# A change to a kernel

A Trainium2 kernel in raw Bass. Each change is traced through the code before it is run; then its result is given, and at the end why.

## The inputs

From the reference program:

~~~python
D_MODEL = 1024
BATCH = 1
SEQ = 256
DEPTH = 2
HEAD_DIM = 64
ROPE_THETA = 10000.0
NORM_EPS = 1e-6
Q_BLOCK = 128
NEG_INF = -1e30
NSA_Q_HEADS = 8
NSA_KV_HEADS = 2
NSA_GROUP = NSA_Q_HEADS // NSA_KV_HEADS
N_BRANCH = 3
CMP_LEN = 32
CMP_STRIDE = 16
CMP_HIDDEN = 256
SLC_LEN = 64
SLC_TOPN = 16
WIN_LEN = 512
FORCE_BONUS = 1e4
DIL_PAIRS = ((128, 1), (512, 4), (2048, 16))
DIL_N_GROUPS = len(DIL_PAIRS)
DIL_HEADS_PER_GROUP = 4
DIL_SLOT_HEADS = DIL_N_GROUPS * DIL_HEADS_PER_GROUP
DIL_MAX_WINDOW = max(w for w, _ in DIL_PAIRS)
SB_HEADS = D_MODEL // HEAD_DIM
D_FF = 2816
CONV_WIDTH = 3
NSA_Q_COLS = NSA_Q_HEADS * HEAD_DIM
NSA_KV_COLS = 2 * N_BRANCH * NSA_KV_HEADS * HEAD_DIM
NSA_GATE_COLS = NSA_Q_HEADS * N_BRANCH
DIL_COLS = 3 * DIL_SLOT_HEADS * HEAD_DIM
EVEN_IN = NSA_Q_COLS + NSA_KV_COLS + NSA_GATE_COLS + DIL_COLS
EVEN_OUT = NSA_Q_HEADS * HEAD_DIM + DIL_HEADS_PER_GROUP * HEAD_DIM
ODD_IN = 3 * SB_HEADS * HEAD_DIM
ODD_OUT = SB_HEADS * HEAD_DIM
def setup_inputs(seed: int = 0) -> dict:
    key = jax.random.key(seed)
    ks = jax.random.split(key, 13)
    n_even = (DEPTH + 1) // 2
    n_odd = DEPTH // 2
    f32 = jnp.float32
    def w(k, shape, fan_in):
        return jax.random.normal(k, shape, f32) * fan_in ** -0.5
    return {
        'x': jax.random.normal(ks[0], (BATCH, SEQ, D_MODEL), f32),
        'norm_g': 1.0 + 0.05 * jax.random.normal(ks[1], (DEPTH, 4, D_MODEL), f32),
        'even_w_in': w(ks[2], (n_even, D_MODEL, EVEN_IN), D_MODEL),
        'even_w_out': w(ks[3], (n_even, EVEN_OUT, D_MODEL), EVEN_OUT),
        'cmp_pe': 0.02 * jax.random.normal(ks[4], (n_even, 2, CMP_LEN, HEAD_DIM), f32),
        'cmp_w1': w(ks[5], (n_even, 2, CMP_LEN * HEAD_DIM, CMP_HIDDEN), CMP_LEN * HEAD_DIM),
        'cmp_w2': w(ks[6], (n_even, 2, CMP_HIDDEN, HEAD_DIM), CMP_HIDDEN),
        'odd_w_in': w(ks[7], (n_odd, D_MODEL, ODD_IN), D_MODEL),
        'odd_w_out': w(ks[8], (n_odd, ODD_OUT, D_MODEL), ODD_OUT),
        'ffn_w_up': w(ks[9], (DEPTH, D_MODEL, 2 * D_FF), D_MODEL),
        'ffn_conv_w': w(ks[10], (DEPTH, CONV_WIDTH, 2 * D_FF), CONV_WIDTH),
        'ffn_conv_b': 0.02 * jax.random.normal(ks[11], (DEPTH, 2 * D_FF), f32),
        'ffn_w_down': w(ks[12], (DEPTH, D_FF, D_MODEL), D_FF),
    }
def setup_inputs(seed=0):
    import zlib
    import numpy as np
    out = dict(_drawn_inputs(seed))
    spreads = {}
    factors = {}
    for name, (base, spread) in spreads.items():
        noise = np.random.default_rng([zlib.crc32(name.encode()), seed]).standard_normal(out[name].shape)
        drawn = base * np.exp(spread * noise) if base else spread * noise
        out[name] = jnp.asarray(drawn.astype(out[name].dtype))
    for name, factor in factors.items():
        out[name] = (out[name] * factor).astype(out[name].dtype)
    return out
~~~

## The kernel

This version passes the check below. Parts that the changes do not touch are left out, as marked.

~~~python
from contextlib import ExitStack
import numpy as np
import concourse.bass as bass
from concourse import mybir
F32 = mybir.dt.float32
F32R = mybir.dt.float32r
BF16 = mybir.dt.bfloat16
U32 = mybir.dt.uint32
ALU = mybir.AluOpType
ACT = mybir.ActivationFunctionType
AX = mybir.AxisListType
P = 128
SEQ = 256
TT = SEQ // P
D = 1024
KT = D // P
HD = 64
EPS = 1e-6
NEG = -1e30
NSA_HEADS = 8
NSA_G = 2
NSA_PER = NSA_HEADS // NSA_G
BRANCH = 3
CMP_LEN = 32
CMP_STRIDE = 16
NC = (SEQ - CMP_LEN) // CMP_STRIDE + 1
CPAD = 32
NCP = 16
CM = P // NCP
CMP_H = 256
CKT = CMP_LEN * HD // P
DIL = (1, 4, 16)
DIL_WINDOW = (128, 512, 2048)
NG = len(DIL)
SLOTS = 4
D_FF = 2816
FT = D_FF // P
TAPS = 3
SB_HEADS = 16
SCALE = HD ** -0.5
BLK = 512
UNIT = 4 * BLK
RING = 4
LOOK = 2
UP_CHUNKS = 2 * FT * P // BLK
EVEN_KT = (NSA_HEADS + SLOTS) * HD // P
STAGES = [("in0", 7 * 2 + 4), ("out0", 2 * EVEN_KT // 4), ("up0", UP_CHUNKS * 2), ("down0", 2 * FT // 4),
          ("in1", 6 * 2), ("out1", 2 * KT // 4), ("up1", UP_CHUNKS * 2), ("down1", 2 * FT // 4)]
FIRST_UNIT = {}
NUNITS = 0
for _name, _n in STAGES:
    FIRST_UNIT[_name] = NUNITS
    NUNITS += _n
TQ, TDQ, TDK, TSLC, TWIN = 0, 4, 10, 16, 17
V_KC, V_VC, V_SLC, V_WIN, V_DIL = 0, 128, 256, 384, 512
TABLES, LATE = 3, 6
def build(nc, x, weights, wgate, cmpw2, pe2, gpre, gpost, convw, rope, ropec, cmask, rows, masks, identf, tri,
          out):
    ctx = ExitStack()
    with ctx:
        def sem(name):
            return ctx.enter_context(nc.semaphore(name))
        def sb(name, shape, dt=F32, c=ctx):
            return c.enter_context(nc.sbuf_tensor(name, shape, dt))
        h = sb("h", [P, TT, D])
        xn = sb("xn", [P, TT, D])
        xhi = sb("xhi", [P, KT, SEQ], F32R)
        xlo = sb("xlo", [P, KT, SEQ], F32R)
        raw = sb("raw", [P, RING, UNIT])
        whi = sb("whi", [P, RING, UNIT], F32R)
        wlo = sb("wlo", [P, RING, UNIT], F32R)
        c_gpre = sb("c_gpre", [P, D])
        c_gpost = sb("c_gpost", [P, D])
# ... lines 74 to 103 left out
        b = a.enter_context(ExitStack())
        t12 = sb("t12", [P, 2, TT, BLK], F32, b)
        mask_f = t12[:, 0, :, :].rearrange("p t (m c) -> p (t m) c", c=SEQ)
        c_wg = sb("c_wg", [P, KT, NSA_HEADS * BRANCH], F32, b)
        x2 = sb("x2", [P, 4, P], F32, b)
        gatesT = x2[0:2 * CPAD, 0:2, :].rearrange("p k c -> p (k c)")
# ... lines 110 to 131 left out
        ps = ctx.enter_context(nc.psum_tensor("ps", [P, 8, BLK], F32))
# ... lines 133 to 137 left out
        out_done = sem("out_done")
        raw_in = [sem(f"raw_in{s}") for s in range(RING)]
        first_in = [sem(f"first_in{i}") for i in range(4)]
        first_hi, first_lo = sem("first_hi"), sem("first_lo")
        hi_done, lo_done, unit_used = sem("hi_done"), sem("lo_done"), sem("unit_used")
        half_set, mask_cast = sem("half_set"), sem("mask_cast")
        pre_sq, pre_ms, pre_rstd, pre_xn, pre_tr, pre_hi, pre_lo = (
            sem("pre_" + s) for s in ("sq", "ms", "rstd", "xn", "tr", "hi", "lo"))
        y_done = [sem(f"y_done{t}") for t in range(TT)]
        post_sq, post_ms, post_rstd, post_yg, post_h = (
# ... lines 148 to 165 left out
        sb_z, sb_absd, sb_exp1, sb_ln, sb_spd, sb_sph, sb_spl, sb_cum, sb_prob, sb_pv, sb_ohi, sb_olo = (
            sem("sb_" + s) for s in ("z", "absd", "exp1", "ln", "spd", "sph", "spl", "cum", "prob", "pv", "ohi", "olo"))
        up_tok, up_staged, up_turned, up_ident, up_tap1, up_free, up_gelu, up_hf, up_hi, up_lo = (
            sem("up_" + s) for s in ("tok", "staged", "turned", "ident", "tap1", "free", "gelu", "hf", "hi", "lo"))
        EVEN_STEPS = [("unit", 0, 0), ("unit", 0, 1), ("gate",), ("unit", 1, 0), ("gateT",), ("x2T",), ("unit", 1, 1),
# ... lines 171 to 175 left out
        ODD_STEPS = [("unit", c, half) for c in range(6) for half in range(2)]
        ODD_TILE = {1: 0, 2: SB_HEADS // 2, 3: 4, 4: SB_HEADS // 2 + 4}
        EVEN_ACT = 3
        EVEN_ROT = 5
        ITEMS = [("dil", j, t) for j in range(SLOTS) for t in range(TT)] + \
                [("nsa", i, t) for i in range(NSA_PER) for t in range(TT)]
        NI = len(ITEMS)
        TURNS = [n for n, (kind, j, t) in enumerate(ITEMS) if t == TT - 1 and (kind == "nsa" or j % 2)]
        PC_TURN, PC_VALUES = 2, (4, 6)
        SPLIT_AT = (14, 15, 16, 17)
        NP = SB_HEADS // 2
        def sb_bank(n):
            return 2 * ((n + 2) % 3)
        def s_half(n):
            return 4 * (n % 2)
        NSA0 = SLOTS // 2
        TILE_OF = [j // 2 if kind == "dil" else NSA0 + j for kind, j, _ in ITEMS]
        def turns_before(n):
            return sum(1 for m in TURNS if m < n)
        def wide_before(n):
            return sum(1 for m in range(n) if ITEMS[m][2])
        def ends(steps, first):
            u, found = first, {}
            for step in steps:
                if step[0] in ("unit", "cmp1"):
                    u += 1
                    if step[2] == 1:
                        found[step[:2]] = u
            return found
        EVEN_END, ODD_END = ends(EVEN_STEPS, FIRST_UNIT["in0"]), ends(ODD_STEPS, FIRST_UNIT["in1"])
        TILE_MAJOR = [(c, t) for t in range(TT) for c in range(2)]
        HALF_MAJOR = [(c, t) for c in range(2) for t in range(TT)]
        Y_ORDER = [TILE_MAJOR, HALF_MAJOR, HALF_MAJOR, HALF_MAJOR]
        Y_BANK = (0, 4, 2, 4)
        T_BANK = (4, 4, 0, 0)
        UP_BANK = (4, 6)
        HALVED = 2
        def uhalf(i):
            return slice(i * UNIT // 2, (i + 1) * UNIT // 2)
        def colhalf(c):
            return slice(c * BLK, (c + 1) * BLK)
        def maps_of(n):
            return NG if ITEMS[n][0] == "dil" else 4
        block = ctx.enter_context(nc.Block())
        @block.sync
        def _(sp):
            sp.dma_start(h[:, 0, :], x[0:P, :]).then_inc(x_in[0], 16)
            for u in range(HALVED):
                for i in range(2):
                    sp.dma_start(raw[:, u, uhalf(i)], weights[u, :, uhalf(i)]).then_inc(first_in[2 * u + i], 16)
            sp.dma_start(h[:, 1, :], x[P:2 * P, :]).then_inc(x_in[1], 16)
            for u in range(HALVED, RING):
                sp.dma_start(raw[:, u, :], weights[u]).then_inc(raw_in[u], 16)
            for signal, dst, src in ((wg_in, c_wg[:], wgate), (tables_in, mask_f, masks), (tables_in, c_rope[:], rope),
                                     (tables_in, c_pe2[:], pe2), (late_in, c_w2[:], cmpw2),
                                     (late_in, c_ropec[:], ropec), (late_in, c_cmask[:], cmask),
                                     (late_in, c_rows[:], rows), (late_in, c_tri[:], tri), (late_in, c_conv[:], convw)):
                sp.dma_start(dst, src).then_inc(signal, 16)
            rounds = (NUNITS - RING) // RING
            with sp.Fori(0, rounds) as i:
                for s in range(RING):
                    sp.wait_ge(lo_done, RING * i + (s + 1))
                    sp.dma_start(raw[:, s, :], weights[bass.ds(RING * i + (RING + s), 1)]
                                 .rearrange("u p n -> (u p) n")).then_inc(raw_in[s], 16)
            for u in range(RING + rounds * RING, NUNITS):
                sp.wait_ge(lo_done, u - RING + 1)
                sp.dma_start(raw[:, u % RING, :], weights[u]).then_inc(raw_in[u % RING], 16)
            for t in range(TT):
                for c in range(2):
                    sp.wait_ge(post_h, 2 * (3 * TT + t) + c + 1)
                    sp.dma_start(out[t * P:(t + 1) * P, colhalf(c)], h[:, t, colhalf(c)]).then_inc(out_done, 16)
            sp.wait_ge(out_done, 16 * 2 * TT)
        @block.scalar
        def _(act):
            def load_gain(dst, src, p, signal):
                act.dma_start(dst[:], src[p:p + 1, :].partition_broadcast(P)
                              .rearrange("p a n -> p (a n)")).then_inc(signal, 16)
# ... lines 253 to 255 left out
            def split(slot, at, wait_used):
                act.wait_ge(raw_in[slot], 16 * (at[1] - (1 if slot < HALVED else 0)))
                if wait_used:
                    act.wait_ge(unit_used, at[0] - (RING - 1))
                act.copy(whi[:, slot, :], raw[:, slot, :]).then_inc(hi_done, 1)
            def split_half(u, i):
                slot = u % RING
                if u < HALVED:
                    act.wait_ge(first_in[2 * u + i], 16)
                elif i == 0:
                    act.wait_ge(raw_in[slot], 16 * (u // RING + 1 - (1 if slot < HALVED else 0)))
                    act.wait_ge(unit_used, u - (RING - 1))
                act.copy(whi[:, slot, uhalf(i)], raw[:, slot, uhalf(i)]).then_inc(hi_done if i else first_hi, 1)
            def split_ahead(u):
                v = u + LOOK
                if v < NUNITS:
                    split(v % RING, (v, v // RING + 1), v >= RING)
            def squares(p, t):
                for c in range(2):
                    if p == 0:
                        act.wait_ge(x_in[t], 16)
                    else:
                        act.wait_ge(post_h, 2 * ((p - 1) * TT + t) + c + 1)
                    act.activation(xn[:, t, colhalf(c)], h[:, t, colhalf(c)], ACT.Square, scale=D ** -0.5,
                                   accum_out=meanh[:, 0, t, c:c + 1]).then_inc(pre_sq, 1)
            def pre(p):
                squares(p, 0)
                post_squares(p - 1, 1)
                pre_his(p, 0)
                squares(p, 1)
                pre_his(p, 1)
                if p < 3:
                    next_gpre(p)
                load_gain(c_gpost, gpost, p, gpost_in)
            def next_gpre(p):
                act.wait_ge(pre_xn, 2 * TT * (p + 1))
                load_gain(c_gpre, gpre, p + 1, gpre_in)
            def pre_his(p, t):
                for c in range(2):
                    act.wait_ge(pre_tr, 2 * (p * TT + t) + c + 1)
                    act.copy(xhi[:, 4 * c:4 * c + 4, t * P:(t + 1) * P],
                             ps[:, T_BANK[p] + 2 * t + c, :].rearrange("p (k c) -> p k c", c=P)).then_inc(pre_hi, 1)
            def post_squares(p, part):
                order = Y_ORDER[p]
                cut = 2 if p == 0 else 3
                for c, t in order[:cut] if part == 0 else order[cut:]:
                    act.wait_ge(y_done[t], 2 * p + c + 1)
                    act.activation(xn[:, t, colhalf(c)], ps[:, Y_BANK[p] + 2 * t + c, :], ACT.Square,
                                   scale=D ** -0.5, accum_out=meanh[:, 1, t, c:c + 1]).then_inc(post_sq, 1)
            def plain_stage(name, ahead=0):
                for u in range(FIRST_UNIT[name] + ahead, FIRST_UNIT[name] + dict(STAGES)[name]):
                    split_ahead(u)
            squares(0, 0)
            split_half(0, 0)
            pre_his(0, 0)
            split_half(0, 1)
            split_half(1, 0)
            split_half(1, 1)
            squares(0, 1)
            pre_his(0, 1)
            next_gpre(0)
            load_gain(c_gpost, gpost, 0, gpost_in)
            def it_probs(n):
                kind, _, t = ITEMS[n]
                s, w, o, v = n % 2, P * (t + 1), s_half(n), n % 4
                act.wait_ge(it_max, n + 1)
                if n >= 2:
                    act.wait_ge(it_turned, n - 1)
                if kind == "dil":
                    act.activation(probs[:, s, 0:NG * w].rearrange("p (m c) -> p m c", c=w),
                                   psh[:, o:o + NG, 0:w], ACT.Exp, bias=stat[:, v, 0:1],
                                   accum_out=stat[:, v, 4:5]).then_inc(it_exp, 1)
                else:
                    for m in range(4):
                        act.activation(probs[:, s, m * w:(m + 1) * w], psh[:, o + m, 0:w], ACT.Exp,
                                       bias=stat[:, v, m:m + 1], accum_out=stat[:, v, 4 + m:5 + m]).then_inc(it_exp, 1)
            def it_turned_out(n):
                k = min(BLK, maps_of(n) * (ITEMS[n][2] + 1) * P)
                act.wait_ge(it_turned, n + 1)
                if n >= 2:
                    act.wait_ge(it_pv, n - 1)
                act.copy(probsT[:, n % 2, 0:k], ps[:, 4, 0:k]).then_inc(it_pT0, 1)
            def it_hi(n):
                act.wait_ge(ot_turned, turns_before(n) + 1)
                act.copy(xhi[:, TILE_OF[n], :], ps[:, 6 + n % 2, SEQ:2 * SEQ]).then_inc(ot_hi, 1)
            u = FIRST_UNIT["in0"]
            for step in EVEN_STEPS:
                if step[0] in ("unit", "cmp1"):
# ... lines 344 to 349 left out
                elif step == ("unit", 0, 1):
                    act.wait_ge(unit_used, EVEN_END["unit", 0])
                    for t in range(TT):
                        src = ps[:, t, 0:4 * HD].rearrange("p (k d) -> p k d", d=HD).unsqueeze(2)
                        act.copy(xn[:, 0, t * BLK:(t + 1) * BLK].rearrange("p (k e d) -> p k e d", e=2, d=HD),
                                 src.to_broadcast([P, 4, 2, HD]))
                    act.copy(vbuf[:, :, V_SLC:BLK], ps[:, 0:2, V_SLC:BLK]).then_inc(in_free_act, 1)
                elif step == ("gate",):
                    act.wait_ge(gate_ready, 1)
# ... lines 359 to 371 left out
                elif step[0] == "turn":
                    c = step[1]
                    n = 2 if c == 5 else 4
                    act.wait_ge(turned, c)
                    act.copy(qkT[:, 4 * (c - 1):4 * (c - 1) + n, :], psh[:, 8:8 + n, :]).then_inc(turned_out, 1)
# ... lines 377 to 392 left out
            for n in range(NI + 2):
# ... lines 394 to 402 left out
                if n in SPLIT_AT:
                    k = SPLIT_AT.index(n)
                    split_half(FIRST_UNIT["out0"] + LOOK + k // 2, k % 2)
            plain_stage("out0", 2)
            post_squares(0, 0)
            def ffn(layer):
                pre(2 * layer + 1)
                act.wait_ge(late_in, 16 * LATE)
                act.preload_act_table_set("gelu_apprx_tanh_and_others")
                u0, k0 = FIRST_UNIT[f"up{layer}"], layer * UP_CHUNKS
                def identities(par, at, cofs):
                    act.wait_ge(unit_used, u0 + 2 + 2 * at)
                    for bank in range(2):
                        for m in (2 * bank, 2 * bank + 1):
                            act.activation(conv[:, par, m, :], psh[:, 4 * par + m, :], ACT.Identity,
                                           scale=c_conv[:, bass.ds(cofs + (4 * m + 2), 1)],
                                           bias=c_conv[:, bass.ds(cofs + (4 * m + 3), 1)]).then_inc(up_ident, 1)
                def gelu(par, at):
                    act.wait_ge(up_free, 1 + k0 + 1 + at)
                    act.activation(act_g[:, par], conv[:, par, 0:2, :], ACT.Gelu_apprx_tanh).then_inc(up_gelu, 1)
                def hidden_hi(par, at, tile):
                    act.wait_ge(up_hf, 1 + k0 + 1 + at)
                    act.copy(hid_hi[:, tile, :], hidf[:, par]).then_inc(up_hi, 1)
                split_ahead(u0)
                act.wait_ge(up_tok, layer + 1)
                act.copy(xn[:, 0, 0:BLK], ps[:, UP_BANK[layer], :]).then_inc(up_staged, 1)
                split_ahead(u0 + 1)
                act.wait_ge(unit_used, u0 + 2)
                act.copy(xn[:, 1, 0:BLK], ps[:, UP_BANK[layer] + 1, :]).then_inc(up_staged, 1)
                act.wait_ge(up_turned, layer + 1)
                identities(0, 0, layer * UP_CHUNKS * 16)
                with act.Fori(0, (UP_CHUNKS - 1) // 2) as i:
                    for j in range(2):
                        par = (1 + j) % 2
                        for half in range(2):
                            v = u0 + 2 + 2 * j + half + LOOK
                            split(v % RING, (4 * i + v, i + (v // RING + 1)), True)
                        gelu(1 - par, 2 * i + j)
                        if j == 0:
                            act.wait_ge(up_hf, 1 + k0 + 2 * i)
                        else:
                            act.wait_ge(up_hf, 1 + k0 + 2 * i + 1)
                        identities(par, 2 * i + (1 + j), (2 * i + (1 + j)) * 16 + layer * UP_CHUNKS * 16)
                        hidden_hi(1 - par, 2 * i + j, bass.ds(4 * i + 2 * j, 2))
                last = UP_CHUNKS - 1
                split_ahead(FIRST_UNIT[f"down{layer}"])
                gelu(last % 2, last)
                hidden_hi(last % 2, last, slice(2 * last, 2 * last + 2))
# ... lines 451 to 453 left out
            def sb_soft(n):
                s = n % 3
                act.wait_ge(sb_absd, n + 1)
                act.activation(sb_sp[:, s], sb_sp[:, s], ACT.Exp).then_inc(sb_exp1, 1)
                act.wait_ge(sb_exp1, n + 1)
                act.activation(sb_sp[:, s], sb_sp[:, s], ACT.Ln, bias=1.0).then_inc(sb_ln, 1)
            def sb_soft_hi(n):
                act.wait_ge(sb_spd, n + 1)
                if n >= 2:
                    act.wait_ge(sb_cum, 2 * (n - 1))
                act.copy(sb_sphi[:, n % 2], sb_sp[:, n % 3]).then_inc(sb_sph, 1)
            def sb_weights(n):
                if n >= 2:
                    act.wait_ge(sb_pv, n - 1)
                for hd in range(2):
                    act.wait_ge(sb_cum, 2 * n + hd + 1)
                    act.activation(sb_a[:, n % 2, hd], ps[:, sb_bank(n) + hd, 0:384], ACT.Exp).then_inc(sb_prob, 1)
            def sb_hi(n):
                act.wait_ge(sb_pv, n + 1)
                act.copy(xhi[:, n, :], ps[:, 6 + n % 2, 0:SEQ]).then_inc(sb_ohi, 1)
            pre(2)
            u = FIRST_UNIT["in1"]
            for step in ODD_STEPS:
                if step[0] == "unit":
# ... lines 478 to 482 left out
                    if step[2] == 1:
# ... lines 484 to 487 left out
                        if c in (0, 5):
                            act.wait_ge(unit_used, ODD_END["unit", c])
                            act.copy(vbuf[:, :, (c // 5) * BLK:(c // 5 + 1) * BLK],
                                     ps[:, 2 * (c % 2):2 * (c % 2) + 2, :]).then_inc(in_free_act, 1)
            for n in range(NP + 1):
# ... lines 493 to 505 left out
        def _(dve):
            def split(slot, at):
                dve.wait_ge(hi_done, at + 1)
                dve.tensor_tensor(wlo[:, slot, :], raw[:, slot, :], whi[:, slot, :].bitcast(F32),
                                  ALU.subtract).then_inc(lo_done, 1)
            def split_half(u, i):
                slot = u % RING
                before = u if u < HALVED else HALVED + u - (FIRST_UNIT["out0"] + LOOK)
                if i == 0:
                    dve.wait_ge(first_hi, before + 1)
                else:
                    dve.wait_ge(hi_done, u + 1)
                    dve.wait_ge(first_lo, before + 1)
                dve.tensor_tensor(wlo[:, slot, uhalf(i)], raw[:, slot, uhalf(i)], whi[:, slot, uhalf(i)].bitcast(F32),
                                  ALU.subtract).then_inc(lo_done if i else first_lo, 1)
            def split_ahead(u):
                v = u + LOOK
                if v < NUNITS:
                    split(v % RING, v)
            def pre_ms_of(p, t):
                dve.wait_ge(pre_sq, 2 * (p * TT + t + 1))
                dve.tensor_scalar(ms[:, 0, t:t + 1], meanh[:, 0, t, 0:1], meanh[:, 0, t, 1:2], EPS, ALU.add,
                                  ALU.add).then_inc(pre_ms, 1)
            def pre_normed(p, t):
                dve.wait_ge(gpre_in, 16 * (p + 1))
                dve.wait_ge(pre_rstd, p * TT + t + 1)
                for c in range(2):
                    dve.scalar_tensor_tensor(xn[:, t, colhalf(c)], h[:, t, colhalf(c)], rstd[:, 0, t:t + 1],
                                             c_gpre[:, colhalf(c)], ALU.mult, ALU.mult).then_inc(pre_xn, 1)
            def pre_los(p, t, halves=range(2)):
                tok = slice(t * P, (t + 1) * P)
                for c in halves:
                    dve.wait_ge(pre_hi, 2 * (p * TT + t) + c + 1)
                    dve.tensor_tensor(xlo[:, 4 * c:4 * c + 4, tok],
                                      ps[:, T_BANK[p] + 2 * t + c, :].rearrange("p (k c) -> p k c", c=P),
                                      xhi[:, 4 * c:4 * c + 4, tok].bitcast(F32), ALU.subtract).then_inc(pre_lo, 1)
            def post_gain(p, c, t):
                dve.wait_ge(post_sq, 4 * p + Y_ORDER[p].index((c, t)) + 1)
                dve.tensor_tensor(xn[:, t, colhalf(c)], ps[:, Y_BANK[p] + 2 * t + c, :], c_gpost[:, colhalf(c)],
                                  ALU.mult).then_inc(post_yg, 1)
            def post_ms_of(p, t):
                dve.wait_ge(post_sq, 4 * p + Y_ORDER[p].index((1, t)) + 1)
                dve.tensor_scalar(ms[:, 1, t:t + 1], meanh[:, 1, t, 0:1], meanh[:, 1, t, 1:2], EPS, ALU.add,
                                  ALU.add).then_inc(post_ms, 1)
            def post_residual(p, t):
                dve.wait_ge(post_yg, 2 * TT * p + (2 * t + 2 if Y_ORDER[p] is TILE_MAJOR else TT + t + 1))
                dve.wait_ge(post_rstd, TT * p + t + 1)
                for c in range(2):
                    dve.scalar_tensor_tensor(h[:, t, colhalf(c)], xn[:, t, colhalf(c)], rstd[:, 1, t:t + 1],
                                             h[:, t, colhalf(c)], ALU.mult, ALU.add).then_inc(post_h, 1)
            def junction(p):
                dve.wait_ge(gpost_in, 16 * (p + 1))
                post_gain(p, 0, 0)
                if Y_ORDER[p] is HALF_MAJOR:
                    post_gain(p, 0, 1)
                post_ms_of(p, 0)
                post_gain(p, 1, 0)
                post_residual(p, 0)
                if p < 3:
                    pre_ms_of(p + 1, 0)
                    pre_normed(p + 1, 0)
                if Y_ORDER[p] is TILE_MAJOR:
                    post_gain(p, 0, 1)
                post_ms_of(p, 1)
                if Y_ORDER[p] is HALF_MAJOR:
                    post_gain(p, 1, 1)
                if p < 3:
                    pre_los(p + 1, 0, (0,))
                if Y_ORDER[p] is TILE_MAJOR:
                    post_gain(p, 1, 1)
                if p < 3:
                    pre_los(p + 1, 0, (1,))
# ... lines 578 to 592 left out
            def rotate(c):
                bank = 2 * (c % 2)
                dve.wait_ge(unit_used, EVEN_END["unit", c])
                if c >= 2:
                    dve.wait_ge(staged, TT * (c - 1))
                parts = {1: [(0, 8, 0)], 2: [(0, 8, 0)], 3: [(0, 4, 0), (4, 8, 1)], 4: [(0, 8, 1)], 5: [(0, 4, 1)]}[c]
                for t in range(TT):
                    src = ps[:, bank + t, :].rearrange("p (h d) -> p h d", d=HD)
                    t1 = t12[:, 0, t, :].rearrange("p (h d) -> p h d", d=HD)
                    t2 = t12[:, 1, t, :].rearrange("p (h d) -> p h d", d=HD)
# ... lines 603 to 612 left out
                    ins.then_inc(rope_parts, 1)
            u = FIRST_UNIT["in0"]
            for step in EVEN_STEPS:
                if step[0] in ("unit", "cmp1"):
                    split_ahead(u)
                    u += 1
                if step == ("unit", 0, 0):
                    dve.wait_ge(wg_done, 1)
                    dve.tensor_tensor(wg_parts[:, :, CPAD:CPAD + NSA_HEADS * BRANCH], c_wg[:],
                                      wg_parts[:, :, 0:NSA_HEADS * BRANCH].bitcast(F32), ALU.subtract).then_inc(wg_done, 1)
                elif step[0] == "unit" and step[2] == 1 and 1 <= step[1] <= 5:
                    if step[1] == 1:
                        dve.wait_ge(tables_in, 16 * TABLES)
# ... lines 626 to 710 left out
            def it_maxima(n):
                kind, _, t = ITEMS[n]
                s, w, o, m = n % 4, P * (t + 1), s_half(n), maps_of(n)
                dve.wait_ge(it_scores, n + 1)
                if kind == "dil":
                    dve.tensor_reduce(stat[:, s, 0:1], psh[:, o:o + m, 0:w], AX.XY, ALU.max,
                                      negate=True).then_inc(it_max, 1)
                else:
                    dve.tensor_reduce(stat[:, s, 0:4], psh[:, o:o + 4, 0:w], AX.X, ALU.max,
                                      negate=True).then_inc(it_max, 1)
            def it_turned_out(n):
                if ITEMS[n][2] == 0:
                    return
                k = maps_of(n) * 2 * P
                dve.wait_ge(it_turned, n + 1)
                if n >= 2:
                    dve.wait_ge(it_pv, n - 1)
                dve.tensor_copy(probsT[:, n % 2, BLK:k], ps[:, 5, 0:k - BLK]).then_inc(it_pT1, 1)
            exps = [sum(1 if ITEMS[k][0] == "dil" else 4 for k in range(n + 1)) for n in range(NI)]
            done = {"coef": 0, "o": 0}
# ... lines 731 to 763 left out
            def it_lo(n):
                tile = TILE_OF[n]
                dve.wait_ge(ot_hi, turns_before(n) + 1)
                dve.tensor_tensor(xlo[:, tile, :], ps[:, 6 + n % 2, SEQ:2 * SEQ], xhi[:, tile, :].bitcast(F32),
                                  ALU.subtract).then_inc(ot_lo, 1)
# ... lines 769 to 771 left out
            for n in range(NI + 2):
# ... lines 773 to 779 left out
                elif n in PC_VALUES:
                    t = PC_VALUES.index(n)
                    dve.wait_ge(oc_ready, t + 1)
                    dve.tensor_copy(xn[:, t, NSA0 * P:NSA0 * P + BLK], ps[:, 5, :]).then_inc(oc_out, 1)
                if n - 2 in TURNS:
                    it_lo(n - 2)
# ... lines 786 to 790 left out
            def plain_stage(name, ahead=0):
                for u in range(FIRST_UNIT[name] + ahead, FIRST_UNIT[name] + dict(STAGES)[name]):
                    split_ahead(u)
            plain_stage("out0", 2)
            junction(0)
            def ffn(layer):
                u0, k0 = FIRST_UNIT[f"up{layer}"], layer * UP_CHUNKS
                def taps(par, at, cofs):
                    for bank in range(2):
                        dve.wait_ge(up_ident, 4 * (k0 + at) + 2 * (bank + 1))
                        for m in (2 * bank, 2 * bank + 1):
                            ins = dve.scalar_tensor_tensor(
# ... lines 803 to 805 left out
                    for bank in range(2):
                        dve.wait_ge(up_tap1, 2 * (k0 + at) + (bank + 1))
                        for m in (2 * bank, 2 * bank + 1):
                            ins = dve.scalar_tensor_tensor(
# ... lines 810 to 824 left out
            def sb_minus_abs(n):
                z = ps[:, sb_bank(n):sb_bank(n) + 2, 0:384].bitcast(U32)
                dve.wait_ge(sb_z, n + 1)
                if n >= 3:
                    dve.wait_ge(sb_spl, n - 2)
                dve.tensor_scalar(sb_sp[:, n % 3].bitcast(U32), z, 0x80000000, None, ALU.bitwise_or).then_inc(sb_absd, 1)
            def sb_softplus(n):
                sp = sb_sp[:, n % 3]
                dve.wait_ge(sb_ln, n + 1)
                dve.scalar_tensor_tensor(sp, ps[:, sb_bank(n):sb_bank(n) + 2, 0:384], 0.0, sp, ALU.max,
                                         ALU.add).then_inc(sb_spd, 1)
            def sb_softplus_lo(n):
                dve.wait_ge(sb_sph, n + 1)
                dve.tensor_tensor(sb_splo[:, n % 2], sb_sp[:, n % 3], sb_sphi[:, n % 2].bitcast(F32),
                                  ALU.subtract).then_inc(sb_spl, 1)
            def sb_lo(n):
                dve.wait_ge(sb_ohi, n + 1)
                dve.tensor_tensor(xlo[:, n, :], ps[:, 6 + n % 2, 0:SEQ], xhi[:, n, :].bitcast(F32),
                                  ALU.subtract).then_inc(sb_olo, 1)
            u = FIRST_UNIT["in1"]
            for step in ODD_STEPS:
                if step[0] == "unit":
# ... lines 847 to 852 left out
                    elif step == ("unit", 5, 1):
                        sb_softplus_lo(0)
                    if step[1] in ODD_TILE and step[2] == 1:
                        c = step[1]
                        dve.wait_ge(unit_used, ODD_END["unit", c])
                        b0 = 4 * (c % 2)
                        dve.tensor_scalar(qkT[:, ODD_TILE[c]:ODD_TILE[c] + 4, :], psh[:, b0:b0 + 4, :],
                                          SCALE if c % 2 else 1.0, None, ALU.mult).then_inc(turned_out, 1)
            for n in range(NP + 2):
                if n + 1 < NP:
# ... lines 863 to 875 left out
        def _(pool):
# ... lines 877 to 883 left out
            def power(p, which, t, ready, done):
                pool.wait_ge(ready, TT * p + t + 1)
                pool.tensor_tensor(rstd[:, which, t:t + 1], ms[:, which, t:t + 1], mhalf[:], ALU.pow).then_inc(done, 1)
# ... lines 887 to 898 left out
            for c in range(1, 6):
                n = 256 if c == 5 else 512
                for t in range(TT):
                    pool.wait_ge(rope_parts, TT * (c - 1) + t + 1)
                    if c == 2 and t == 0:
                        pool.wait_ge(x2_turned, 1)
                    if c >= 3 and t == 0:
                        pool.wait_ge(turned, c - 2)
                    pool.tensor_tensor(xn[:, c % 2, t * BLK:t * BLK + n], t12[:, 0, t, 0:n], t12[:, 1, t, 0:n],
                                       ALU.add).then_inc(staged, 1)
            def junction(p):
                for t in range(TT):
                    power(p, 1, t, post_ms, post_rstd)
                    if p < 3:
                        power(p + 1, 0, t, pre_ms, pre_rstd)
# ... lines 914 to 916 left out
                def hidden(par, at, tile):
                    pool.wait_ge(up_gelu, k0 + 1 + at)
                    pool.tensor_tensor(hidf[:, par], act_g[:, par], conv[:, par, 2:4, :], ALU.mult).then_inc(up_hf, 1)
                    pool.wait_ge(up_hi, k0 + 1 + at)
                    pool.tensor_tensor(hid_lo[:, tile, :], hidf[:, par], hid_hi[:, tile, :].bitcast(F32),
                                       ALU.subtract).then_inc(up_lo, 1)
# ... lines 923 to 935 left out
        def _(pe):
            def pre(p, t):
                for c in range(2):
                    pe.wait_ge(pre_xn, 2 * (p * TT + t) + c + 1)
                    for k in range(4 * c, 4 * c + 4):
                        ins = pe.transpose(psq[:, 4 * T_BANK[p] + 8 * t + k, :], xn[:, t, k * P:(k + 1) * P], c_identf[:])
                    ins.then_inc(pre_tr, 1)
            def three(out, s_hi, s_lo, m_hi, m_lo, start, stop, shared=False):
                pe.matmul(out, s_hi, m_hi, start=start, stop=False, skip_group_check=shared)
                pe.matmul(out, s_hi, m_lo, start=False, stop=False, skip_group_check=shared)
                return pe.matmul(out, s_lo, m_hi, start=False, stop=stop, skip_group_check=shared)
            def tile_block(slot, b, kt, ohi, olo, t, out, start, stop):
                cols, tok = slice(b * BLK, (b + 1) * BLK), slice(t * P, (t + 1) * P)
                return three(out, ohi[:, kt, tok], olo[:, kt, tok], whi[:, slot, cols], wlo[:, slot, cols], start, stop)
            def token_block(slot, b, kt, ohi, olo, banks, start, stop):
                for t in range(TT):
                    ins = tile_block(slot, b, kt, ohi, olo, t, ps[:, banks[t], :], start, stop)
                return ins
            def in_unit(u, bank, half):
                slot = u % RING
                pe.wait_ge(lo_done, u + 1)
                for b in range(4):
                    kt = 4 * half + b
                    ins = token_block(slot, b, kt, xhi, xlo, (bank, bank + 1), kt == 0, kt == KT - 1)
                ins.then_inc(unit_used, 1)
            def channel_blocks(slot, par, half):
                for m in range(4):
                    for b in range(4):
                        kt = 4 * half + b
                        cols = slice(b * BLK + m * P, b * BLK + (m + 1) * P)
                        ins = three(psh[:, 4 * par + m, :], whi[:, slot, cols], wlo[:, slot, cols],
                                    xhi[:, kt, :], xlo[:, kt, :], kt == 0 and m % 2 == 0, kt == KT - 1, True)
                ins.then_inc(unit_used, 1)
            def channel_unit(u, par, half):
                pe.wait_ge(lo_done, u + 1)
                channel_blocks(u % RING, par, half)
            def first_units(u0, p, bank=0, tile_ready=None):
                for t in range(TT):
                    for kt in range(KT):
                        u, b = u0 + kt // 4, kt % 4
                        if t == 0 and kt == KT - (2 if p == 0 else 1):
                            pre(p, 1)
                        if b == 0:
                            pe.wait_ge(pre_lo, 2 * (p * TT + t) + kt // 4 + 1)
                            if p > 0:
                                pe.wait_ge(lo_done, u + 1)
                            elif t == 0:
                                pe.wait_ge(first_lo, u + 1)
                        elif b == 2 and p == 0 and t == 0:
                            pe.wait_ge(lo_done, u + 1)
                        ins = tile_block(u % RING, b, kt, xhi, xlo, t, ps[:, bank + t, :], kt == 0, kt == KT - 1)
                        if t == TT - 1 and b == 3:
                            ins.then_inc(unit_used, 1)
                    if t == 0 and tile_ready is not None:
                        ins.then_inc(tile_ready, 1)
            def out_blocks(name, p, kts, ohi, olo, first, last, ready=None, tiles=range(TT)):
                u0, y0 = FIRST_UNIT[name], Y_BANK[p]
                for blk in range(first, last):
                    c, kt, u, b = blk // kts, blk % kts, u0 + blk // 4, blk % 4
                    if b == 0 or blk == first:
                        pe.wait_ge(lo_done, u + 1)
                    if ready is not None and c == 0:
                        ready(kt, tiles)
                    for t in tiles:
                        ins = tile_block(u % RING, b, kt, ohi, olo, t, ps[:, y0 + 2 * t + c, :], kt == 0, kt == kts - 1)
                        if kt == kts - 1:
                            ins.then_inc(y_done[t], 1)
                    if b == 3 and tiles[-1] == TT - 1:
                        if kt == kts - 1:
                            pe.wait_ge(y_done[TT - 1], 2 * p + c + 1)
                            pe.sem_inc(unit_used, 1)
                        else:
                            ins.then_inc(unit_used, 1)
            def out_proj(name, p, kts, ohi, olo, first, ready=None):
                tail = 2 * kts - 8
                out_blocks(name, p, kts, ohi, olo, first, tail, ready)
                for t in range(TT):
                    out_blocks(name, p, kts, ohi, olo, max(first, tail), 2 * kts, ready, (t,))
            pe.wait_ge(ident_in, 16)
            pre(0, 0)
            def it_qk(n):
                kind, j, t = ITEMS[n]
                o, w = s_half(n), P * (t + 1)
                tok = slice(t * P, (t + 1) * P)
                if n >= 2:
                    pe.wait_ge(it_exp, exps[n - 2])
                if n == 2 * SLOTS:
                    pe.wait_ge(turned_out, 5)
                if kind == "dil":
                    for g in range(NG):
                        hd = g * SLOTS + j
                        rows = slice(HD * (hd % 2), HD * (hd % 2) + HD)
                        pe.matmul(psh[:, o + g, 0:w], qkT[rows, TDQ + hd // 2, tok], qkT[rows, TDK + hd // 2, 0:w],
                                  start=g != 1, stop=False, skip_group_check=True)
                    msk = c_mask[:, 0:NG, :] if t else c_mask[:, 0:NG, P:SEQ]
                    pe.matmul(psh[:, o:o + 2, 0:w], c_identb[:], msk[:, 0:2, :], start=False, stop=True,
                              skip_group_check=True)
                    pe.matmul(psh[:, o + 2, 0:w], c_identb[:], msk[:, 2, :], start=False, stop=True,
                              skip_group_check=True).then_inc(it_scores, 1)
                    return
                for g in range(NSA_G):
                    rows = slice(g * HD, (g + 1) * HD)
# ... lines 1038 to 1044 left out
            def it_turn(n):
# ... lines 1046 to 1048 left out
                if n >= 1:
                    pe.wait_ge(it_pT0, n)
                if t and wide_before(n):
                    pe.wait_ge(it_pT1, wide_before(n))
                if n == PC_TURN + 1:
# ... lines 1054 to 1063 left out
            def compressed_turn():
                pe.wait_ge(it_pT1, wide_before(PC_TURN))
                pe.wait_ge(cs_step, 9)
                pe.wait_ge(vc_zero, 2)
                for t in range(TT):
                    ins = pe.transpose(psq[:, 20 + t, :], pcm[:, CM * t:CM * (t + 1), :].rearrange("p m n -> p (m n)"),
                                       c_identf[:])
                ins.then_inc(pc_turned, 1)
            def compressed_values(n):
                pe.wait_ge(it_pT1, wide_before(n))
                pe.wait_ge(pc_out, 1)
                pe.matmul(ps[:, 5, :], pcT[:, PC_VALUES.index(n), :], vc[:].rearrange("p m d -> p (m d)"), start=True,
                          stop=True).then_inc(oc_ready, 1)
            def it_values(n):
                kind, j, t = ITEMS[n]
                s, bank = n % 2, 6 + n % 2
                pe.wait_ge(it_pT0, n + 1)
                if t:
# ... lines 1082 to 1087 left out
                for m in range(maps):
                    if kind == "dil":
                        v0, col = V_DIL + (m * SLOTS + j) * HD, 0
                    else:
                        v0, col = (V_SLC, V_WIN)[m % 2] + (m // 2) * HD, m * HD
                    for kt in range(t + 1):
                        k = m * (t + 1) + kt
                        ins = pe.matmul(ps[:, bank, col:col + HD], probsT[:, s, k * P:(k + 1) * P],
                                        vbuf[:, kt, v0:v0 + HD], start=k == 0, stop=k == maps * (t + 1) - 1,
                                        skip_group_check=True)
                ins.then_inc(it_pv, 1)
            def out_turn(n):
                tile = TILE_OF[n]
                pe.wait_ge(it_o, outs[n])
                for t in range(TT):
                    ins = pe.transpose(psq[:, 4 * (6 + n % 2) + 2 + t, :], xn[:, t, tile * P:(tile + 1) * P], c_identf[:])
                ins.then_inc(ot_turned, 1)
            exps = [sum(1 if ITEMS[k][0] == "dil" else 4 for k in range(n + 1)) for n in range(NI)]
            outs = [sum(1 if ITEMS[k][0] == "dil" else 2 for k in range(n + 1)) for n in range(NI)]
            u = FIRST_UNIT["in0"]
            for step in EVEN_STEPS:
                if step == ("unit", 6, 1):
                    pe.wait_ge(in_free_act, EVEN_ACT - 1)
                    it_qk(1)
                if step[0] == "unit":
                    c, half = step[1:]
                    if c >= 2 and half == 0:
                        if c == 2:
                            pe.wait_ge(in_free_act, 1)
                        else:
                            pe.wait_ge(rope_parts, TT * (c - 2))
                    if c == 6:
# ... lines 1120 to 1165 left out
                elif step[0] == "cmp1":
                    kind, half = step[1:]
                    if half == 0:
                        pe.wait_ge(xb_split, 1)
                        pe.wait_ge(xb_pad, 1)
                    pe.wait_ge(lo_done, u + 1)
                    for b in range(8):
                        kt = 8 * half + b
# ... lines 1174 to 1224 left out
            def operand(kt, tiles):
                n = max(m for m in TURNS if TILE_OF[m] == kt)
                pe.wait_ge(ot_lo, turns_before(n) + 1)
# ... lines 1228 to 1233 left out
            def ffn(layer):
                pre(2 * layer + 1, 0)
                u0, k0 = FIRST_UNIT[f"up{layer}"], layer * UP_CHUNKS
                def up_chunk(par, slots, at):
                    for half in range(2):
                        pe.wait_ge(lo_done, at[half] + 1)
                        channel_blocks(slots[half], par, half)
                first_units(u0, 2 * layer + 1, UP_BANK[layer], up_tok)
# ... lines 1242 to 1270 left out
            def sb_sums(n):
                s = sb_bank(n)
                pe.wait_ge(sb_spl, n + 1)
                for hd in range(2):
                    for part in (sb_sphi, sb_splo):
                        pe.matmul(ps[:, s + hd, 0:384], tri_r[:, 0, :], part[:, n % 2, hd, :], start=False, stop=False,
                                  skip_group_check=True)
                        ins = pe.matmul(ps[:, s + hd, P:SEQ], tri_r[:, 1, :], part[:, n % 2, hd, SEQ:SEQ + P],
                                        start=False, stop=part is sb_splo, skip_group_check=True)
                    ins.then_inc(sb_cum, 1)
            def sb_values(n):
                if n >= 2:
                    pe.wait_ge(sb_olo, n - 1)
                for hd in range(2):
                    pe.wait_ge(sb_prob, 2 * n + hd + 1)
                    v0 = (2 * n + hd) * HD
                    o = ps[HD * hd:HD * hd + HD, 6 + n % 2, :]
                    pe.matmul(o[:, 0:SEQ], vbuf[:, 0, v0:v0 + HD], sb_a[:, n % 2, hd, 0:SEQ], start=True, stop=False)
                    ins = pe.matmul(o[:, P:SEQ], vbuf[:, 1, v0:v0 + HD], sb_a[:, n % 2, hd, SEQ:SEQ + P], start=False,
                                    stop=True)
                ins.then_inc(sb_pv, 1)
            pre(2, 0)
            u = FIRST_UNIT["in1"]
            for step in ODD_STEPS:
                if step[0] == "unit":
                    c, half = step[1:]
                    if c == 5:
                        pe.wait_ge(turned_out, EVEN_ROT + (2 if half == 0 else 4))
                        sb_scores(half)
                    if c >= 2 and half == 0:
# ... lines 1301 to 1311 left out
            def pairs(kt, tiles):
                pe.wait_ge(sb_olo, kt + 1)
# ... lines 1314 to 1332 left out
def lay_out(x, norm_g, even_w_in, even_w_out, cmp_pe, cmp_w1, cmp_w2, odd_w_in, odd_w_out, ffn_w_up, ffn_conv_w,
            ffn_conv_b, ffn_w_down):
    f32 = np.float32
    def blocks_in(w):
        k, n = w.shape
        v = w.reshape(k // (4 * P), 4, P, n // BLK, BLK)
        return v.transpose(3, 0, 2, 1, 4).reshape(-1, P, UNIT)
    def blocks_out(w):
        k, n = w.shape
        v = w.reshape(k // P, P, n // BLK, BLK).transpose(2, 0, 1, 3).reshape(-1, 4, P, BLK)
        return v.transpose(0, 2, 1, 3).reshape(-1, P, UNIT)
# ... lines 1344 to 1358 left out
    def up(layer):
        v = ffn_w_up[layer].reshape(D, 2, UP_CHUNKS, 2 * P).transpose(0, 2, 1, 3).reshape(D, 2 * D_FF)
        return blocks_in(v)
# ... lines 1362 to 1372 left out
    def rotary(pos):
        inv = np.power(f32(10000.0), -np.arange(HD // 2, dtype=f32) / f32(HD // 2)).astype(f32)
        ang = pos.astype(f32)[:, None] * inv[None, :]
        cos, sin = np.cos(ang), np.sin(ang)
        return np.stack([np.concatenate([cos, cos], 1), np.concatenate([-sin, sin], 1)])
# ... lines 1378 to 1380 left out
    ropec = np.tile(rotary(ends), (1, 2, 1)).transpose(1, 0, 2)
# ... lines 1382 to 1396 left out
def kernel(**inputs):
    import concourse.bacc as bacc
    from concourse.bass_utils import run_bass_kernel_spmd
    arrays = lay_out(**{n: np.asarray(v) for n, v in inputs.items()})
    nc = bacc.Bacc("TRN2", target_bir_lowering=False, num_devices=1)
    args = {n: nc.dram_tensor(f"in_{n}", v.shape, mybir.dt.from_np(v.dtype), kind="ExternalInput").ap()
            for n, v in arrays.items()}
    out = nc.dram_tensor("out_0", (SEQ, D), F32, kind="ExternalOutput").ap()
    build(nc, out=out, **args)
    r = run_bass_kernel_spmd(nc, [{f"in_{n}": v for n, v in arrays.items()}], core_ids=[0])
    return r.results[0]["out_0"].reshape(1, SEQ, D)
~~~

## The check

Each version is built for the chip and then run in the instruction-level simulator with its race detector on. The run must end, and the outputs must be finite and agree with the reference within bounds. A version can fail by a data race, a semaphore race, a deadlock, NaN or inf, wrong values, a read of memory that it has not written, or a refusal by the build. The simulator fills memory that was never written with NaN and refuses most reads of bytes that still belong to an earlier tile.

## Change 1, to the kernel above

~~~diff
--- before.py
+++ after.py
@@ -970,21 +970,35 @@
                 pe.wait_ge(lo_done, u + 1)
                 channel_blocks(u % RING, par, half)
             def first_units(u0, p, bank=0, tile_ready=None):
+                def products(x, w, u, blocks, t):
+                    for b in blocks:
+                        kt = 4 * (u - u0) + b
+                        ins = pe.matmul(ps[:, bank + t, :], x[:, kt, t * P:(t + 1) * P],
+                                        w[:, u % RING, b * BLK:(b + 1) * BLK], start=kt == 0 and x is xhi and w is whi,
+                                        stop=kt == KT - 1 and x is xlo)
+                    return ins
                 for t in range(TT):
-                    for kt in range(KT):
-                        u, b = u0 + kt // 4, kt % 4
-                        if t == 0 and kt == KT - (2 if p == 0 else 1):
+                    for i in range(2):
+                        u = u0 + i
+                        pe.wait_ge(pre_hi, 2 * (p * TT + t) + i + 1)
+                        if p == 0 and t == 0:
+                            pe.wait_ge(first_hi, u + 1)
+                            products(xhi, whi, u, (0, 1), t)
+                            pe.wait_ge(first_lo, u + 1)
+                            products(xhi, wlo, u, (0, 1), t)
+                            pe.wait_ge(hi_done, u + 1)
+                            products(xhi, whi, u, (2, 3), t)
+                            pe.wait_ge(lo_done, u + 1)
+                            products(xhi, wlo, u, (2, 3), t)
+                        else:
+                            pe.wait_ge(lo_done, u + 1)
+                            products(xhi, whi, u, range(4), t)
+                            products(xhi, wlo, u, range(4), t)
+                        if t == 0 and i == 1:
                             pre(p, 1)
-                        if b == 0:
-                            pe.wait_ge(pre_lo, 2 * (p * TT + t) + kt // 4 + 1)
-                            if p > 0:
-                                pe.wait_ge(lo_done, u + 1)
-                            elif t == 0:
-                                pe.wait_ge(first_lo, u + 1)
-                        elif b == 2 and p == 0 and t == 0:
-                            pe.wait_ge(lo_done, u + 1)
-                        ins = tile_block(u % RING, b, kt, xhi, xlo, t, ps[:, bank + t, :], kt == 0, kt == KT - 1)
-                        if t == TT - 1 and b == 3:
+                        pe.wait_ge(pre_lo, 2 * (p * TT + t) + i + 1)
+                        ins = products(xlo, whi, u, range(4), t)
+                        if t == TT - 1:
                             ins.then_inc(unit_used, 1)
                     if t == 0 and tile_ready is not None:
                         ins.then_inc(tile_ready, 1)
~~~

### Trace

1. The diff has one file region, inside PE's `first_units`.
 - (a) It adds a helper `products(x, w, u, blocks, t)`. The helper issues matmuls from `xhi`/`xlo` and `whi`/`wlo` into `ps[:, bank + t, :]`, with new start and stop expressions.
 - (b) The `kt` loop becomes `for i in range(2)`. The first wait is now on `pre_hi`, and for p = 0, t = 0 there are waits on `first_hi`, `first_lo`, `hi_done` and `lo_done`.
 - (c) `pre(p, 1)` moves to after the `xhi` products of i = 1.
 - (d) The wait on `pre_lo` moves to just before the `xlo` products.
 - (e) `then_inc(unit_used, 1)` now follows the last `xlo` product. `tile_ready` stays.

2. Helper arithmetic. For i = 0 and b = 0..3, kt is 0..3; for i = 1 it is 4..7. The old code formed `hi*hi`, `hi*lo`, `lo*hi` per kt with stationary `ohi`/`olo` and moving `whi`/`wlo`. The new one forms `xhi*whi`, `xhi*wlo`, `xlo*whi` over the same kt. Each output gets 24 products, as before. Shapes are [128,128] by [128,512], both F32R in SBUF, with output of one 2 KiB bank. These are legal.

3. Start flag. It is true only for kt = 0 with `xhi` and `whi`. That product is the first of each t in both branches: blocks (0, 1) begin with b = 0, and so does range(4). Stop is true only for kt = 7 with `xlo`, the last product. One start clears the bank's bits and the other 23 accumulate. Order among sums changes only fp32 rounding.

4. Do the new p = 0 waits cover the weights? ACT's `split_half(0, 0)` raises `first_hi` to 1 and covers columns 0..1023, blocks 0 and 1. `split_half(0, 1)` raises `hi_done` to 1 and covers blocks 2 and 3. Unit 1 gives 2 and 2. DVE's halves raise `first_lo` to 1 and 2 and `lo_done` to 1 and 2. PE waits `u + 1`, with u = 0 then 1. Each operand is read after its writer's increment. All increments of each semaphore come from one engine, and no count can be filled by another half.

5. Does the wait for `lo_done` 2 before `pre(0, 1)` close a cycle? Previously `pre(0, 1)` came at kt = 6, ahead of the `b == 2` wait for `lo_done` 2. ACT issues `split_half(1, 1)` before `squares(0, 1)` and `pre_his(0, 1)`, so the high part does not need the second tile's transposes. DVE's startup order lies in the omitted lines (578 to 592). Only a DVE queue that puts `split_half(1, 1)` behind `pre_los(0, 1)` would block, and nothing printed shows that. It remains an unseen place, not a finding.

6. `unit_used`: t = 1 increments once for i = 0 and once for i = 1, two in total, matching the old `b == 3` at kt = 3 and kt = 7. The last product of t = 0 carries `tile_ready` only, which is legal as before. For t = 1 nothing else is attached to that instruction.

7. The moved `pre_lo` wait. It used to stand ahead of the first matmul of each half: `pe.wait_ge(pre_lo, 2 * (p * TT + t) + kt // 4 + 1)`. It protected the read of `xlo`, and it also ordered DVE's read of the transposed tile. That read is `ps[:, T_BANK[p] + 2 * t + c, :]` in `pre_los`. Does any product now write a bank that this read still uses?
 - p = 0: `T_BANK[0]` = 4, so reads are in banks 4, 5 (t = 0) and 6, 7 (t = 1). The helper's default bank 0 gives outputs 0 and 1. The call itself is not printed, but the parameter's default and ACT's read of `ps[:, t, ...]` for unit 0 agree. No overlap.
 - p = 3: `T_BANK[3]` = 0, reads in banks 0..3. `UP_BANK[1]` = 6, outputs 6 and 7. No overlap.
 - p = 1: `first_units(u0, 2 * layer + 1, UP_BANK[layer], up_tok)` has layer = 0, so bank = `UP_BANK[0]` = 4. `T_BANK[1]` is also 4. The t = 0, c = 0 transposes lie in bank 4, and the first product of t = 0 writes bank 4.

8. Follow p = 1, t = 0, i = 0. PE's `pre(1, 0)` transposes k = 0..3 into bank 4 and raises `pre_tr` to 5. ACT's `pre_his(1, 0)` waits for 5, copies bank 4 to `xhi` and raises `pre_hi` to 5. Two engines wait for `pre_hi` >= 5. DVE in `pre_los(1, 0, (0,))` then reads `ps[:, 4, :]` over the whole bank and raises `pre_lo` to 5. PE in the new code waits `2 * (1 * 2 + 0) + 0 + 1` = 5 on `pre_hi` and then writes `ps[:, 4, :]` with start true.

9. Does the other PE wait order them? It is `pe.wait_ge(lo_done, u + 1)` with u = FIRST_UNIT["up0"]. DVE writes that unit's low part by `split_ahead(u0 - 2)`, in `plain_stage("out0", 2)`. That call stands before `junction(0)`, and `pre_los(1, 0, (0,))` is inside `junction(0)`, so the count can be reached before DVE reads bank 4. PE's wait on `pre_lo` 5 comes only after eight matmuls into bank 4. Nothing orders DVE's read against PE's first write.

10. Effect on the machine: in the junction DVE also has `post_ms_of(0, 1)` and a `post_gain` ahead of `pre_los`, so its read can be late and take product values in place of the transposed xn. The Trainium skill's PSUM page says a TensorE write and a VectorE read of one bank and quadrant at once raise a collision, and that hardware does not arbitrate. Here both the same bytes and the same bank are in play.

11. Other places. At i = 1, output is still bank 4 while the DVE read for c = 1 is in bank 5, so that half is harmless. At t = 1, bank 5 is written after `pre_lo` reached 6, which closes it. For p = 2, `T_BANK[2]` = 0 and unit 0 of the odd layer is read from banks 0 and 1, suggesting the same overlap in bank 0; the call is in omitted lines.

12. Weighing. Startup p = 0 looks sound apart from DVE's unseen order. The first defect met is at p = 1: the removed `pre_lo` wait was the only order between DVE's read of bank 4 and PE's overwrite. It does not depend on hidden lines, and a race detector should report it before wrong values would be compared. The forecast is a data race in PSUM bank 4.

Verdict before the run: it fails with a data race (chance of passing: 3 in 100).

### Result

The version failed with a data race.

~~~text
PsumBankConflict: PSUM bank conflict (core 0): PE WRITE(ps) and the earlier DVE READ(ps) both use PSUM bank 4, partitions 0-31, and nothing orders them: the earlier instruction is DVE instruction #213 and engine PE is only synchronized with DVE instructions through #210.
Prior Instruction I-1528 : DVE TensorTensor wait:S[pre_hi]>=5 out=[dt.float32r@xlo_set:[[2048, 128], [256, 4], [1, 128]]] in=[dt.float32@ps_set+2048:[[4096, 128], [1, 512]], dt.float32@xhi_set:[[2048, 128], [256, 4], [1, 128]]] op=AluOpType.subtract  update:S[pre_lo]++1
Current Instruction I-3396 :  PE Matmult wait:S[lo_done]>=22 out=[dt.float32@ps_set+2048:[[4096, 128], [1, 512]]] in=[dt.float32r@whi_set+2048:[[8192, 128], [1, 512]], dt.float32r@xhi_set:[[2048, 128], [1, 128]]] start_tensor_calc=True stop_tensor_calc=False tile_size=(128, 128) tile_position=(0, 0) 
~~~

## Trying a fix

Steps 7 to 9 found this. I-1528 is DVE's `pre_los(1, 0, (0,))` read of bank 4 (#213); I-3396 is PE's first up0 product, synchronized only through DVE #210. PE needs `pre_lo` 5 first; the same guard covers p = 2, likely on bank 0.

~~~diff
--- before.py
+++ after.py
@@ -982,4 +982,6 @@
                         u = u0 + i
                         pe.wait_ge(pre_hi, 2 * (p * TT + t) + i + 1)
+                        if t == 0 and i == 0 and bank == T_BANK[p]:
+                            pe.wait_ge(pre_lo, 2 * (p * TT + t) + i + 1)
                         if p == 0 and t == 0:
                             pe.wait_ge(first_hi, u + 1)
~~~

The wait puts DVE's bank 4 read ahead of PE's first write; bank 5 is closed by `pre_lo` 6 before the second token tile. `pre_los` needs only the transposes and the high copy, both already issued, so no cycle arises. The startup order stays as the change set it. The remaining risk is the omitted call for p = 2 and a later fault hidden so far, but equal banks there would meet the same guard. Chance of passing: 91 in 100.

The patched version passed the check.

The pass confirms the wait: it cures the fault. It does not show that p = 2 calls `first_units` on bank 0, a guess at a left-out call, and the patched version was not run on a chip. Given up is the early start of tile 0's first eight products where the banks match. The forecast's "needs only the transposes and the high copy" names the waits of `pre_los` but leaves out DVE's queue: `post_gain(0, 0, 1)` and `post_ms_of(0, 1)` precede it and wait for `post_sq`. No cycle arises from them, since ACT's `pre(1)` issues `post_squares(0, 1)` before `pre_his(1, 0)`.

## Why change 1 failed

The rule comes from the message and from the Trainium skill's PSUM page: a TensorE write and a VectorE read of one bank and quadrant collide, and hardware does not arbitrate. The old code waited for `pre_lo` 5 before its first product, which protected the shared bank. A chip could be harmed too (not run): status 1004, or products read in place of the transposed `xn`.

The trace in hindsight. The forecast was right. Steps 7 and 8 decided it.

Step 9 is false where it says "DVE writes that unit's low part by `split_ahead(u0 - 2)`, in `plain_stage("out0", 2)`". That stage runs only u = 20, which splits unit 22. Unit 21 is split in halves: ACT's `SPLIT_AT` loop covers 20 and 21, and DVE's `split_half` counts from `FIRST_UNIT["out0"] + LOOK`. The DVE call itself is left out, but the message confirms the missing order.

The runs got past the startup doubt of step 5. Step 11's p = 2 overlap rested on a left-out call and was not reached by the failing run. It is likely real; the patched version's guard applies there too if the banks match.

To carry over. When a wait is moved later to start work early, check every other access that it ordered before that work, such as a VectorE read of the PSUM bank the first product overwrites, and compare the bank tables for each phase.
